# A change to a kernel

A Trainium2 kernel in Tile. Each change is traced through the code before it is run; then its result is given, and at the end why.

## The inputs

From the reference program:

~~~python
D_MODEL = 1024
BATCH = 1
SEQ = 1024
DEPTH = 2
GRID_W = 64
CTX_LEN = 256
HEAD_DIM = 64
FOURIER_GROUPS = 4
FOURIER_GROUP_CH = 64
FOURIER_W = FOURIER_GROUPS * FOURIER_GROUP_CH
G_HEADS = 8
G_KV = 2
G_GROUP = G_HEADS // G_KV
W_HEADS = 4
W_KV = 2
W_GROUP = W_HEADS // W_KV
WINDOW = 128
Q_BLOCK = 128
N_BRANCH = 3
SPLIT_SIZES = (FOURIER_W,
               G_HEADS * HEAD_DIM, G_KV * HEAD_DIM, G_KV * HEAD_DIM,
               W_HEADS * HEAD_DIM, W_KV * HEAD_DIM, W_KV * HEAD_DIM,
               N_BRANCH * D_MODEL)
IN_W = sum(SPLIT_SIZES)
ROPE_THETA = 10000.0
N_EXPERTS = 16
CAPACITY_FACTOR = 2
EXPERT_FF = D_MODEL
EPS = 1e-6
NEG_INF = -1e30
kernel_name = "hybrid_dit_fourier_gqa_window_ecmoe"
_drawn_inputs = setup_inputs
def setup_inputs(seed: int = 0) -> dict:
    key = jax.random.key(seed)
    ks = jax.random.split(key, 24)
    D, F, E = D_MODEL, EXPERT_FF, N_EXPERTS
    nrm = jax.random.normal
    f32 = jnp.float32
    return {
        "x": nrm(ks[0], (BATCH, SEQ, D), f32),
        "c": nrm(ks[1], (BATCH, D), f32),
        "ctx": nrm(ks[2], (BATCH, CTX_LEN, D), f32),
        "c_ctx": nrm(ks[3], (D,), f32),
        "w_ada": nrm(ks[4], (DEPTH, D, 6 * D), f32) * (0.5 * D ** -0.5),
        "b_ada": nrm(ks[5], (DEPTH, 6 * D), f32) * 0.01,
        "norm1_g": 1.0 + 0.05 * nrm(ks[6], (DEPTH, D), f32),
        "w_in": nrm(ks[7], (DEPTH, D, IN_W), f32) * D ** -0.5,
        "q_norm_g": 1.0 + 0.05 * nrm(ks[8], (DEPTH, HEAD_DIM), f32),
        "k_norm_g": 1.0 + 0.05 * nrm(ks[9], (DEPTH, HEAD_DIM), f32),
        "sink": 0.5 * nrm(ks[10], (DEPTH, W_HEADS), f32),
        "w_br_fourier": nrm(ks[11], (DEPTH, FOURIER_W, D), f32) * FOURIER_W ** -0.5,
        "w_br_global": nrm(ks[12], (DEPTH, G_HEADS * HEAD_DIM, D), f32) * (G_HEADS * HEAD_DIM) ** -0.5,
        "w_br_window": nrm(ks[13], (DEPTH, W_HEADS * HEAD_DIM, D), f32) * (W_HEADS * HEAD_DIM) ** -0.5,
        "w_out": nrm(ks[14], (DEPTH, D, D), f32) * D ** -0.5,
        "norm2_g": 1.0 + 0.05 * nrm(ks[15], (DEPTH, D), f32),
        "w_router": nrm(ks[16], (DEPTH, D, E), f32) * D ** -0.5,
        "w_gate_e": nrm(ks[17], (DEPTH, E, D, F), f32) * D ** -0.5,
        "w_up_e": nrm(ks[18], (DEPTH, E, D, F), f32) * D ** -0.5,
        "w_down_e": nrm(ks[19], (DEPTH, E, F, D), f32) * F ** -0.5,
        "final_g": 1.0 + 0.05 * nrm(ks[20], (D,), f32),
    }
def setup_inputs(seed=0):
    import zlib
    import numpy as np
    out = dict(_drawn_inputs(seed))
    spreads = {}
    factors = {'ctx': 3.194,
     'b_ada': 5.48,
     'norm1_g': 4.922,
     'q_norm_g': 8.0,
     'k_norm_g': 8.0,
     'sink': 8.0,
     'norm2_g': 3.54}
    for name, (base, spread) in spreads.items():
        noise = np.random.default_rng([zlib.crc32(name.encode()), seed]).standard_normal(out[name].shape)
        drawn = base * np.exp(spread * noise) if base else spread * noise
        out[name] = __import__('jax').numpy.asarray(drawn.astype(out[name].dtype))
    for name, factor in factors.items():
        out[name] = (out[name] * factor).astype(out[name].dtype)
    return out
~~~

## The kernel

This version passes the check below. Parts that the changes do not touch are left out, as marked.

~~~python
import itertools
import math
from contextlib import ExitStack
import numpy as np
import concourse.bass as bass
import concourse.tile as tile
from concourse import mybir
from concourse._compat import with_exitstack
F32 = mybir.dt.float32
F32R = mybir.dt.float32r
BF16 = mybir.dt.bfloat16
I32 = mybir.dt.int32
U32 = mybir.dt.uint32
AF = mybir.ActivationFunctionType
OP = mybir.AluOpType
# ... lines 16 to 18 left out
D = 1024
SEQ = 1024
CTX = 256
NE = 16
# ... lines 23 to 35 left out
C_SEL = 7296
# ... lines 37 to 41 left out
    hi = r(a)
    lo = r(a - hi)
# ... lines 44 to 82 left out
    for k0 in range(5):
# ... lines 84 to 89 left out
    for k0 in range(2):
# ... lines 91 to 96 left out
def f(ap):
    return ap.bitcast(F32)
# ... lines 99 to 101 left out
def hybrid_kernel(ctx, tc, x, c, ctxt, c_ctx, w_ada, b_ada, norm1_g, w_in, q_norm_g, k_norm_g,
# ... lines 103 to 105 left out
    V, S, G, PE, SP = nc.vector, nc.scalar, nc.gpsimd, nc.tensor, nc.sync
    if dbg is not None:
        V, S, G, PE, SP = (dbg.wrap(e) for e in (V, S, G, PE, SP))
    mark = dbg.mark if dbg is not None else (lambda *a: None)
    lab = dbg.lab if dbg is not None else (lambda *a: None)
# ... lines 111 to 113 left out
    misc = ctx.enter_context(tc.tile_pool(name="misc", bufs=1))
# ... lines 115 to 118 left out
    dp = ctx.enter_context(tc.tile_pool(name="dp", bufs=1, space=DRAM))
# ... lines 120 to 125 left out
            banks[name] = (bstack.enter_context(tc.tile_pool(name="ps" + name, bufs=bufs, space=PSUM)), n)
    def acc(name):
        pool, n = banks[name]
        return pool.tile([128, n], F32, name="acc" + name)
    def cut_main():
        cut(A=(2, 1024), T=(2, 512), C=(1, 512), O=(1, 512))
    def cut_attn():
        cut(S=(3, 512), T=(2, 512), O=(2, 512), X=(1, 512))
    placed = {}
    def reg(o, n, dt=F32):
        assert 0 <= o and o + n <= ASZ, (o, n)
        if (o, n, dt) not in placed:
            nm = f"a{o}_{n}_{'r' if dt == F32R else 'f'}"
            placed[o, n, dt] = nc.alloc_sbuf_tensor_at(nm, [128, n], dt, offset=slab + 4 * o).ap()
        return placed[o, n, dt]
    def regr(o, n):
        return reg(o, n, F32R)
    xd = dp.tile([SEQ, D], F32, name="xd")
    xcd = dp.tile([CTX, D], F32, name="xcd")
    hd = dp.tile([SEQ, D], F32, name="hd")
    hcd = dp.tile([CTX, D], F32, name="hcd")
# ... lines 147 to 152 left out
    ident = misc.tile([128, 128], F32, name="ident")
# ... lines 154 to 165 left out
    sinkb = misc.tile([128, 4], F32, name="sinkb")
# ... lines 167 to 172 left out
    aff48 = misc.tile([48, 512], F32, name="aff48")
    idxl = misc.tile([128, NE], I32, name="idxl")
    afl = misc.tile([128, NE], F32, name="afl")
    idxc = misc.tile([128, 4], I32, name="idxc")
    afc = misc.tile([32, NE], F32, name="afc")
    class Ring:
# ... lines 179 to 184 stand in the diff
            hi = regr(oh, kk * n).rearrange("p (k n) -> p k n", k=kk)
            raw = reg(ol, kk * n).rearrange("p (k n) -> p k n", k=kk)
            lo = regr(ol, kk * n).rearrange("p (k n) -> p k n", k=kk)
# ... lines 188 to 201 stand in the diff
        return ap.rearrange("(k p) n -> p k n", p=128)
    def mm3(*a):
        mm3_(PE, *a)
    def mm3_(PE, ps, lh, ll, rh, rl, start, stop):
        PE.matmul(ps, lhsT=lh, rhs=rh, start=start, stop=False)
        PE.matmul(ps, lhsT=lh, rhs=rl, start=False, stop=False)
# ... lines 208 to 213 stand in the diff
        return acc("T")
    def rsq(v, n, mean):
        V.tensor_scalar(v, v, mean, EPS, op0=OP.mult, op1=OP.add)
# ... lines 217 to 221 left out
        for _ in range(3):
# ... lines 223 to 234 left out
        pt = accT()
# ... lines 236 to 246 left out
    def ada(units, kk, raws, prods, accs, V=V, G=G, act=False):
# ... lines 248 to 252 left out
        def load():
            i = loaded[0]
            loaded[0] += 1
            if i < len(pieces):
                l, b, _, h = pieces[i]
                SP.dma_start(place(raws[i % len(raws)]),
                             kview(w_ada[l, 128 * kk * h:128 * kk * (h + 1), 512 * b:512 * b + 512]))
        def total(l, b, n, acc_):
            ps = accC()[0:n]
            for t, a in enumerate(acc_):
                hi, lo = t512(128, 512, F32R), t512(128, 512, F32R)
# ... lines 264 to 269 left out
        for _ in range(len(raws) - 1):
# ... lines 271 to 299 left out
        for _, d in due:
            total(*d)
    units1 = [(1, b, 2) for b in range(4)] + [(1, b, 1) for b in range(4, 12)]
    def ada_row(l, b, src, row, bg=None, n=2):
# ... lines 304 to 325 left out
    def ada_first(l, o):
# ... lines 327 to 341 left out
        for b in (0, 3, 1, 2):
            ps = accA()[0:34, 0:512]
            for k in range(8):
                if b < 3:
                    PE.matmul(ps[0:2], lhsT=c2[:, k], rhs=w[b, k // 4][:, k % 4], start=k == 0, stop=k == 7)
                else:
                    hi, lo = w[b, k // 4][k % 4 // 2]
# ... lines 349 to 363 left out
    def norm1(xt):
        nt = len(xt)
# ... lines 366 to 376 left out
    def modulate(xt, t, dst_hi, dst_lo, toff):
        nt = len(xt)
        for k in range(8):
# ... lines 380 to 386 left out
            hs = dst_hi[:, k, toff:toff + n]
# ... lines 388 to 390 left out
    def rope(ps, nh, C, Sn, dst, gain=None):
# ... lines 392 to 407 left out
    def head_rstd(ps, nh):
# ... lines 409 to 412 left out
        V.tensor_reduce(s, jk[:, :n].rearrange("p (h d) -> p h d", h=nh), axis=AX.X, op=OP.add)
        return rsq(s, nh, 1.0 / HD)
    wp = pairs([2048 * i for i in range(6)], 1024)
# ... lines 416 to 422 stand in the diff
    def layer_tables(l):
        SP.dma_start(gqk[:, 0], q_norm_g[l:l + 1, :].to_broadcast([128, 64]))
        SP.dma_start(gqk[:, 1], k_norm_g[l:l + 1, :].to_broadcast([128, 64]))
        SP.dma_start(sinkb, sink[l:l + 1, :].to_broadcast([128, 4]))
    def qtile(ps, blk, tile_i, isctx, kvonly):
        q = CQ if isctx else Q
        j = tile_i
        kj = j if isctx else j + 2
        if blk == 0:
            S.copy((FCB if isctx else FB)[:, j], ps[:, 0:256])
        if blk in (0, 1) and not kvonly:
# ... lines 434 to 449 left out
        if blk in (1, 2):
# ... lines 451 to 462 left out
            elif isctx:
                S.copy(dst, kp)
            else:
                rope(kp, 2, cs[:, j, 0], cs[:, j, 1], dst)
# ... lines 467 to 473 stand in the diff
            c0 = 512 * blk + (256 if kvonly else 0)
            n = 256 if kvonly else 512
            u = [wp.load(kview(w_in[l, 256 * i:256 * i + 256, c0:c0 + n]), 2, n) for i in range(4)]
            for j in range(nt):
# ... lines 478 to 488 stand in the diff
                    for _ in range(fills[0][2]):
                        next(fills[0][1], None)
                if j == 4 and blk == 2 and not isctx:
                    pre2()
            if blk == 1 and not isctx:
                pre2 = fourier_pre()
    def dft_pair(PE, po, YH, YL, yr, yi, cc, th, tl_, cr, ci):
        mm3_(PE, po, YH[:, yr, cc], YL[:, yr, cc], th[:, cr], tl_[:, cr], True, yi is None)
        if yi is not None:
            mm3_(PE, po, YH[:, yi, cc], YL[:, yi, cc], th[:, ci], tl_[:, ci], False, True)
    def dft_chan(PE, S, pf, bh, bl, XH, XL, a0, a1, sgn, ov, sc):
        pv = pf[:, :128 * (a1 - a0)].rearrange("p (a b) -> p a b", b=128)
# ... lines 501 to 504 left out
        S.activation(ov, pv, AF.Copy, scale=sc)
    def fourier_ctx(o):
        th, tl_ = regr(o, 512), regr(o + 512, 512)
        G.dma_start(th, consts[:, C_TCH:C_TCH + 512])
        G.dma_start(tl_, consts[:, C_TCL:C_TCL + 512])
        bh, bl = regr(o + 1024, 384), regr(o + 1408, 384)
        G.dma_start(bh, consts[:, C_BDH:C_BDH + 384])
        G.dma_start(bl, consts[:, C_BDL:C_BDL + 384])
        Y = reg(o + 1792, 512).rearrange("p (a n) -> p a n", a=2)
        YL = regr(o + 1792, 512).rearrange("p (a n) -> p a n", a=2)
        YH = regr(o + 2304, 512).rearrange("p (a n) -> p a n", a=2)
        XH = regr(o + 2816, 512).rearrange("p (a n) -> p a n", a=2)
        XL = regr(o + 3328, 512).rearrange("p (a n) -> p a n", a=2)
        FT = reg(o + 3840, 256)
        V.tensor_add(Y[:, 0], FCB[:, 0], FCB[:, 1])
        V.tensor_sub(Y[:, 1], FCB[:, 0], FCB[:, 1])
        S.copy(YH, Y)
        V.tensor_sub(YL, Y, f(YH))
        yield
# ... lines 524 to 530 stand in the diff
            yield
            dft_chan(PE, S, accT(), bh, bl, XH, XL, 0, 2, 1, FT.rearrange("p (b a) -> p a b", a=2), 1.0 / 128)
            SP.dma_start(odc[128 * ct:128 * ct + 128, :], FT)
            yield
    FYH = regr(0, 2048).rearrange("p (a n) -> p a n", a=8)
    FYL = regr(2048, 2048).rearrange("p (a n) -> p a n", a=8)
    def fourier_pre():
        AB = reg(0, 2048).rearrange("p (a n) -> p a n", a=8)
# ... lines 539 to 560 left out
    def fourier_lat(V, S, G, PE, bank):
# ... lines 562 to 567 left out
        def load(i):
            if i < len(jobs_):
                k0 = jobs_[i][1]
                th, tl_ = tabs[i] = regr(4096 + 768 * (i % 3), 384), regr(4480 + 768 * (i % 3), 384)
                G.dma_start(th, consts[:, C_TLH + 384 * k0:C_TLH + 384 * k0 + 384])
                G.dma_start(tl_, consts[:, C_TLL + 384 * k0:C_TLL + 384 * k0 + 384])
# ... lines 574 to 579 left out
        for i, (ct, k0) in enumerate(jobs_):
            cc = slice(128 * ct, 128 * ct + 128)
            yr, yi = ylist[k0]
            po = bank()[:, 0:256]
# ... lines 584 to 588 left out
            yield
            if k0 == 4:
                fv = FT.rearrange("p (b a) -> p a b", a=8)
                fm = fv[:, 7:4:-1, ::-1]
                for a0, a1, sgn, ov in ((0, 3, 1, fv[:, 0:3]), (3, 5, 1, fv[:, 3:5]), (1, 4, 2, fm)):
                    lab('four2', ct, a0)
                    dft_chan(PE, S, bank(), bh, bl, XH, XL, a0, a1, sgn, ov, 1.0 / 256)
                    if a0 != 1:
# ... lines 597 to 642 stand in the diff
        o = offs[cnt[name] % len(offs)]
        cnt[name] += 1
        return reg(o, n, dt)
    class Pin:
        def __init__(self, eng):
            self.eng = eng
# ... lines 649 to 656 stand in the diff
        last = -1
        for i in range(1, len(gs)):
            end = gs[i]["s0"] - 1
            early = gs[i - NQ]["s1"] + 1 if i >= NQ else 0
            b0 = min(max(early, int(n) - 2, last + 1), max(end - 2, early, last + 1))
            p3 = min(b0 + 1, max(end - 1, b0))
            n = max(n, p3 + 1)
            left = sum(w[i])
            lim = max(end - 4 + 1, p3 + 1)
            rt = max(rate, left / max(lim - n, 0.5))
            at = []
            for x in w[i]:
                at.append(min(int(n), max(end - 1, p3)))
                n += x / rt
            last = p3
            plan.append((b0, p3, at))
# ... lines 673 to 693 stand in the diff
            (b0, nb) = band
            g = dict(ty=ty, kv=kv, q=q, band=band, sink=sink_, masks=masks, dst=dst, row=row, col=col,
                     keys=[0, 1] + [2 + b0 + i for i in range(nb)])
            gs.append(g)
        if need_ctx:
# ... lines 699 to 708 left out
        for kv in range(2):
            if need_ctx:
                for j in range(2):
                    add(0, (kv,) * 4, CQ[:, j, 256 * kv:256 * kv + 256], (0, 0), False, {}, odc, 256 + 256 * kv, 128 * j)
# ... lines 713 to 731 stand in the diff
            g["m"] = st.tile([128, 4, 3], F32, name="m", bufs=4)
            g["us"] = units(g)
# ... lines 734 to 744 stand in the diff
            for h in range(4):
                us += [(h, 256 + 128 * b0 + 512 * i, min(512, 128 * nb - 512 * i)) for i in range((nb + 3) // 4)]
                us.append((h, 0, 256))
            return us
        def smax(g, u):
            lab('smax', g['i'], u)
# ... lines 751 to 757 stand in the diff
            pend[(ns[0] - 1) % 3] = g["a", u] = (a, lambda: rmax(g, u))
        def rmax(g, u):
            if ("a", u) not in g:
                return
            a, _ = g.pop(("a", u))
            lab('rmax', g['i'], u)
            h, k0, n = g["us"][u]
            V.tensor_reduce(g["m"][:, h, u % g["nu"]:u % g["nu"] + 1], a[:, :n], axis=AX.X, op=OP.max)
        def mdiag(g):
            lab('mdiag', g['i'])
            m = g["m"]
            for i in range(1, g["nu"]):
                V.tensor_max(m[:, :, 0], m[:, :, 0], m[:, :, i])
            if g["sink"]:
                V.tensor_max(m[:, :, 0], m[:, :, 0], sink8)
            g["mr"] = mrs[:, g["i"] % 6]
            V.tensor_copy(g["mr"], m[:, :, 0])
        def mrow(g):
            lab('mrow', g['i'])
            b = sbank()
            for h in range(4):
                PE.transpose(b[0:1, 128 * h:128 * h + 128], f(g["mr"])[:, h:h + 1], ident)
            S.copy(g["qm"][64:65], b[0:1])
        def scores(g, t):
            lab('scores', g['i'], t)
# ... lines 783 to 796 stand in the diff
                          rhs=maskb[:, 1 - mk][:, None, :].to_broadcast([128, 4, 128]),
                          start=False, stop=True, skip_group_check=True)
            p = ring("p", 512)
            S.activation(p, s, AF.Exp, scale=sc)
            g["p", t] = p
        def pv(g, t):
            lab('pv', g['i'], t)
            O, p = OB[g["i"] % 2], g.pop(("p", t))
            last = t == len(g["keys"]) - 1
            for h0, h1 in spans(g):
                c = slice(128 * h0, 128 * h1)
                PE.matmul(O[0:65, c], lhsT=VT[:, g["keys"][t], 2 * g["ty"] + g["kv"][h0], 0:65], rhs=p[:, c],
                          start=t == 0 and h0 == 0, stop=last, skip_group_check=True)
# ... lines 810 to 815 left out
        def outp(g):
            lab('outp', g['i'])
            u, O = ring("u", 512), OB[g["i"] % 2]
            S.copy(u[0:65], O[0:65])
            if g["sink"]:
                V.tensor_add(u[64:65], u[64:65], g["es"][64:65])
            d, c = g["dst"], slice(g["col"], g["col"] + 128)
            j, h0 = g["col"] // 128 + (8 if d is odc else 0), (g["row"] - 256) // 64
            g["rd"] = st.tile([16, 32], F32, name="rd", bufs=4)
            g["rdd"], row = [x[j, h0:h0 + 4].rearrange("h q -> (h q)") for x in (rdd, sdd)]
# ... lines 826 to 829 left out
        def recip(g):
            lab('recip', g['i'])
# ... lines 832 to 840 stand in the diff
        steps = [(g, t) for g in gs for t in range(len(g["keys"]))]
        acts = [[] for _ in range(len(steps) + 12)]
        n0 = 0
        for g in gs:
            g["s0"] = n0
            n0 += len(g["keys"])
            g["s1"] = n0 - 1
# ... lines 848 to 884 stand in the diff
                acts[min(b0 + 0, p3)].append(lambda g=g: prep2(g))
                acts[p3].append(lambda g=g: prep3(g))
                for u, n in enumerate(at):
                    acts[n].append(lambda g=g, u=u: smax(g, u))
                    first[n + 1].append(lambda g=g, u=u: rmax(g, u))
                md = min(at[-1] + 1, g["s0"] - 1)
                acts[md].append(lambda g=g: mdiag(g))
                acts[min(md + 1, g["s0"] - 1)].append(lambda g=g: mrow(g))
            if g["sink"]:
# ... lines 894 to 911 stand in the diff
        t = 1 if isctx else 0
# ... lines 913 to 927 stand in the diff
        def loads():
            def part(k0, k1):
                SP.dma_start(OR[:, k0:k1], odx[128 * k0:128 * k1, c0:c0 + N].rearrange("(k p) n -> p k n", p=128))
            part(0, 2)
            raw, hi, lo = reg(RW + 512, 512), regr(RW, 512), regr(RW + 512, 512)
            for p in (0, 32):
                SP.dma_start(raw[p:p + 6, :N].rearrange("p (j q) -> p j q", q=128),
# ... lines 935 to 938 left out
            for k in range(8):
# ... lines 940 to 942 left out
                if k >= 2:
                    rb = accT()[:, :N]
                    p, q = 32 * (k // 5), 128 * ((k - 2) % 3)
                    for h in (hi, lo):
                        PE.matmul(rb, lhsT=sel[p:p + 6, q:q + 128], rhs=h[p:p + 6, :N], start=h is hi, stop=h is lo)
                    V.tensor_mul(a, a, rb)
                S.copy(OH[:, k], a)
                V.tensor_sub(OL[:, k], a, f(OH[:, k]))
                yield
        def rows_in():
            SP.dma_start(g1b, modd[l][t:t + 1, 2048:3072].to_broadcast([128, 1024]))
# ... lines 954 to 968 stand in the diff
                    def gate(dt, k):
                        mm3(pss[dt][:, 0:N], wh[:, k, dd[dt]], wl[:, k, dd[dt]], HH[:, k], HL[:, k], k == 0, k == 7)
# ... lines 971 to 974 left out
                    for dt in range(2):
                        gp, bp = pss[dt][:, 0:N], pss[dt][:, 512:512 + N]
# ... lines 977 to 994 left out
        def out_proj(nxt):
            un = [wm.load(kview(w_out[l, :, 256 * db:256 * db + 256]), 8, 256) for db in range(2)]
            if nxt:
                nxt[0]()
                ld = nxt[1]()
            for db in range(4):
                dd = slice(256 * db, 256 * db + 256)
                wh, wl = un[db] if db < 2 else wm.load(kview(w_out[l, :, dd]), 8, 256)
# ... lines 1003 to 1015 left out
        def tail():
# ... lines 1017 to 1050 left out
        def soften(lg, i0, i1):
# ... lines 1052 to 1062 left out
            for i in range(n):
                PE.transpose(pt[0:NE, 128 * i:128 * i + 128], af[:, i], ident)
            V.tensor_copy(affdst[:, 128 * i0:128 * i1], pt[0:NE, :128 * n])
        def finish(wlast):
            late_ = [wlast.load(kview(w_out[l, :, 256 * db:256 * db + 256]), 8, 256) for db in (2, 3)] if isctx else None
# ... lines 1068 to 1074 stand in the diff
            def out(i, db):
                dd = slice(256 * db, 256 * db + 256)
                wh, wl = un[db]
                ps = accA()[:, 0:256]
                for k in range(8):
                    mm3(ps, MH[:, k, 128 * i:128 * i + 128], ML[:, k, 128 * i:128 * i + 128], wh[:, k], wl[:, k],
                        k == 0, k == 7)
                yt = t512(128, 512)[:, 0:256]
                V.tensor_mul(yt, ps, g1b[:, dd])
                V.tensor_add(xs[i][:, dd], xs[i][:, dd], yt)
            def p1(i):
                norm2((i,), s2, hs)
            def p2(i):
                route(i, lg, hs)
            def p3(i):
                soften(lg, i, i + 1)
            plan = ("02 03 00 01 p10 10 11 p20 12 13 p11 p30 p21 p31" if isctx else
                    "00 10 01 11 02 03 p10 12 13 p11 p20 20 21 p21 p30 22 23 p12 30 p31 31 p22 32 33 p13 p32 p23 p33")
            for z in plan.split():
                if z[0] == "p":
# ... lines 1095 to 1101 stand in the diff
            s = slice(8 * q, 8 * q + 8)
            V.max(out=v[:, s], in_=a)
            V.max_index(out=vi[:, s], in_max=v[:, s], in_values=a)
            if q < cap // 8 - 1:
                V.match_replace(out=a, in_to_replace=v[:, s], in_values=a, imm_value=-1.0)
            yield
# ... lines 1108 to 1121 left out
        pt = accT()
# ... lines 1123 to 1127 left out
    affc = misc.tile([NE, 256], F32, name="affc")
# ... lines 1129 to 1131 left out
        for _ in topk(affc, NE, 32, topc, PV):
            pass
        v, vf = topc[:, 0:32], topc[:, 64:96]
        pt = accT()
# ... lines 1136 to 1141 left out
    def gather(dst, src, idx, G=G):
        G.indirect_dma_start(out=dst, out_offset=None, in_=src,
                             in_offset=bass.IndirectOffsetOnAxis(ap=idx, axis=0))
    def scatter_add(dst, src, idx):
        G.indirect_dma_start(out=dst, out_offset=bass.IndirectOffsetOnAxis(ap=idx, axis=0),
                             in_=src, in_offset=None, compute_op=OP.add)
    def moe_lat(l):
# ... lines 1149 to 1153 left out
        raw = [reg(b + 1024, 1024)] * 2
# ... lines 1155 to 1160 left out
        def first(e):
# ... lines 1162 to 1164 left out
        for e in range(NE):
            i2 = e % 2
            gather(raw[i2], hd, idxl[:, e:e + 1])
            for q in range(2):
# ... lines 1169 to 1171 left out
                pv = pt.rearrange("p (k n) -> p k n", k=4)
# ... lines 1173 to 1208 left out
        t0 = 0
# ... lines 1210 to 1227 left out
        S.activation(jk, xsel, AF.Square, accum_out=ss)
        y = rsq(ss, 1, 1.0 / D)
        V.scalar_tensor_tensor(xsel, xsel, y, gf, op0=OP.mult, op1=OP.mult)
        G.indirect_dma_start(out=out[0], out_offset=bass.IndirectOffsetOnAxis(ap=idxl[:, NE - 1:NE], axis=0),
                             in_=xsel, in_offset=None)
# ... lines 1233 to 1238 left out
        raw = [reg(b + 2048 + 1024 * i, 1024) for i in range(2)]
# ... lines 1240 to 1242 left out
        X = [regr(b + 7168 + 2560 * i, 2560).rearrange("p (k n) -> p k n", k=8) for i in range(2)]
        ST = [regr(b + 12288, 2560).rearrange("p (k n) -> p k n", k=8)] * 2
        ada_o = [b + 14848 + 512 * i for i in range(5)]
        fill = ada(units1[6:], 1, ada_o[0:2], ada_o[2:3], ada_o[3:5],
                   Pin(V), Pin(G))
# ... lines 1248 to 1330 left out
        for _ in fill:
# ... lines 1332 to 1351 left out
    for l in range(2):
        need_ctx = l == 0
        xsrc = x[0] if l == 0 else xd
        csrc = ctxt[0] if l == 0 else xcd
# ... lines 1356 to 1371 left out
        for _ in norm1(ct):
# ... lines 1373 to 1376 left out
        for _ in modulate(ct, 1, CH, CL, 0):
# ... lines 1378 to 1380 left out
        def tokens_a():
            mark('n1', l)
            yield from na
            yield from modulate(xa, 0, LH, LL, 0)
            spill(0, LH, LL, 0, 512)
            xb.extend(rows(xsrc[768:1024, :], xo[0:2], G))
        def tokens_b():
            yield from norm1(xb)
# ... lines 1389 to 1394 stand in the diff
        for _ in ta:
# ... lines 1396 to 1404 stand in the diff
        fills = [iter(())] * 3
# ... lines 1406 to 1431 stand in the diff
            for n in range(3):
                at(n, lambda p=prev: steps(p, 1))
            at(3, lambda p=prev: steps(p, 99))
            fill = fills[i]
            for n in range(0 if i == 0 else 3, 10):
                at(n, lambda f_=fill, k=4 if i < 2 else 2: steps(f_, k))
            if i == len(chunks) - 1:
# ... lines 1439 to 1441 left out
            gates(hooks)
            if i + 1 < len(chunks):
                out_proj(chunks[i + 1])
                mark('tail', l, i)
                prev = tail()
            else:
                for _ in top:
                    pass
# ... lines 1450 to 1457 stand in the diff
            moe_both(l)
        else:
            for _ in topk(aff48[32:48], NE, 128, top48[32:48]):
                pass
# ... lines 1462 to 1464 left out
_INS = ['x', 'c', 'ctx', 'c_ctx', 'w_ada', 'b_ada', 'norm1_g', 'w_in', 'q_norm_g', 'k_norm_g', 'sink',
# ... lines 1466 to 1468 left out
def kernel(**inputs):
# ... lines 1470 to 1476 left out
    for name in _INS + ['consts']:
        a = make_consts() if name == 'consts' else _np.ascontiguousarray(inputs[name])
        arrays[f"in_{name}_dram"] = a
        args.append(nc.dram_tensor(f"in_{name}_dram", a.shape, _mybir.dt.from_np(a.dtype), kind="ExternalInput").ap())
    for i, (shape, dtype) in enumerate(_OUTS):
        dt = _mybir.dt.from_np(_np.dtype(dtype))
        args.append(nc.dram_tensor(f"out_{i}_dram", shape, dt, kind="ExternalOutput").ap())
# ... lines 1484 to 1488 left out
~~~

## The check

Each version is built for the chip and then run in the instruction-level simulator with its race detector on. The run must end, and the outputs must be finite and agree with the reference within bounds. A version can fail by a data race, a semaphore race, a deadlock, NaN or inf, wrong values, a read of memory that it has not written, or a refusal by the build. The simulator fills memory that was never written with NaN and refuses most reads of bytes that still belong to an earlier tile. Tile gives a tile its slot at its first write; tiles of one tag take their slots in the order in which the code first writes them, while other ready work may be reordered; a deadlock over slots is found when the kernel is built. The race detector takes semaphore waits and drains, with what follows from them, as order. Queue order serves between TensorE's matmuls and transposes, except in the row-tile case below; on another engine it does not order a compute instruction's write after an earlier compute instruction's read, whatever the distance. It also counts as data races, when nothing orders them, two engines on one PSUM bank and 32-partition quadrant, reads included; two matmuls from different row tiles of one tiling mode into one bank and quadrant; and two Pool instructions in which different Q7 cores both read or both write the same 16 partitions, the cores being counted from each operand's start partition. A wait on an engine's compute instruction covers its earlier compute instructions. Most reads of SBUF or PSUM bytes last written under another tensor's name are refused, padding included.

## Change 1, to the kernel above

~~~diff
--- before.py
+++ after.py
@@ -179,6 +179,11 @@
         def __init__(self, hi, lo, n):
             self.hi, self.lo, self.n, self.i = list(hi), list(lo), n, 0
         def load(self, src, kk, n, pool=0):
+            hi, lo, split = self.begin(src, kk, n, pool)
+            for _ in split:
+                pass
+            return hi, lo
+        def begin(self, src, kk, n, pool=0, V=V, S=S, G=G):
             assert kk * n <= self.n
             oh, ol = self.hi[self.i % len(self.hi)], self.lo[self.i % len(self.lo)]
             self.i += 1
@@ -188,14 +193,16 @@
             for dst, s in (src if isinstance(src, list) else [(slice(0, kk), src)]):
                 SP.dma_start(raw[:, dst], s)
             step = max(1, 1024 // n)
-            for k in range(0, kk, step):
-                c = slice(k, min(k + step, kk))
-                S.copy(hi[:, c], raw[:, c])
-                if k // step < pool:
-                    G.tensor_tensor(lo[:, c], raw[:, c], f(hi[:, c]), op=OP.subtract)
-                else:
-                    V.tensor_sub(lo[:, c], raw[:, c], f(hi[:, c]))
-            return hi, lo
+            def split():
+                for k in range(0, kk, step):
+                    c = slice(k, min(k + step, kk))
+                    S.copy(hi[:, c], raw[:, c])
+                    if k // step < pool:
+                        G.tensor_tensor(lo[:, c], raw[:, c], f(hi[:, c]), op=OP.subtract)
+                    else:
+                        V.tensor_sub(lo[:, c], raw[:, c], f(hi[:, c]))
+                    yield
+            return hi, lo, split()
     def pairs(offs, n):
         return Ring(offs, [o + n for o in offs], n)
     def kview(ap):
@@ -208,6 +215,8 @@
         PE.matmul(ps, lhsT=ll, rhs=rh, start=False, stop=stop)
     def accA():
         return acc("A")
+    def accP():
+        return acc("O")
     def accC():
         return acc("C")
     def accT():
@@ -416,7 +425,7 @@
     O_Q, O_V, O_K, O_F, O_FC, O_CQ, O_H = 12288, 18432, 23552, 26112, 28160, 28672, 30208
     Q = reg(O_Q, 6144).rearrange("p (j n) -> p j n", j=8)
     CQ = reg(O_CQ, 1536).rearrange("p (j n) -> p j n", j=2)
-    VT = reg(O_V, 5120).rearrange("p (j h n) -> p j h n", j=10, h=4)
+    VT = reg(O_V, 2640).rearrange("p (j h n) -> p j h n", j=10, h=4)
     KZ = reg(O_K, 2560).rearrange("p (j n) -> p j n", j=10)
     FB = reg(O_F, 2048).rearrange("p (j n) -> p j n", j=8)
     FCB = reg(O_FC, 512).rearrange("p (j n) -> p j n", j=2)
@@ -467,7 +476,7 @@
             h0 = 2 * (blk - 1)
             vv = vp.rearrange("p (h d) -> p h d", h=2)
             S.copy(VT[:, kj, h0:h0 + 2, 0:64], vv)
-    def project(l, hh, hl, nt, isctx, kvonly, fills=()):
+    def project(l, hh, hl, nt, isctx, kvonly, fills=(), front=None):
         fills = list(fills)
         done = 0
         for blk in ((1, 2) if kvonly else (0, 1, 2)):
@@ -478,11 +487,13 @@
                 while fills and fills[0][0] <= done:
                     for _ in fills.pop(0)[1]:
                         pass
-                ps = accA()
+                ps = accP()
                 for k in range(8):
                     wh, wl = u[k // 2]
                     mm3(ps[:, 512 - n:512], hh[:, k, 128 * j:128 * j + 128], hl[:, k, 128 * j:128 * j + 128],
                         wh[:, k % 2], wl[:, k % 2], k == 0, k == 7)
+                    if front and blk == 2 and j >= 4:
+                        next(front, None)
                 qtile(ps[:, 0:512], blk, j, isctx, kvonly)
                 done += 1
                 if fills:
@@ -524,7 +535,7 @@
         for ct in range(2):
             cc = slice(128 * ct, 128 * ct + 128)
             for k0 in range(2):
-                po = acc("C" if k0 else "O")[:, 0:256]
+                po = acc("S")[:, 0:256]
                 dft_pair(PE, po, YH, YL, k0, None, cc, th, tl_, slice(256 * k0, 256 * k0 + 256), None)
                 S.copy(XH[:, k0], po)
                 V.tensor_sub(XL[:, k0], po, f(XH[:, k0]))
@@ -597,46 +608,62 @@
                         yield
                 SP.dma_start(od[128 * ct:128 * ct + 128, :], FT)
                 yield
-    KS = [O_H + 2560 * i for i in range(4)]
+    O_VF, O_L = O_V + 2640, O_H + 8192
     KT = {}
     def k2fill(n):
         return consts[0:64, None, C_K2:C_K2 + 128].to_broadcast([64, n, 128])
-    def build_k(ty, slots, V, S, G, PE, banks_):
-        hl = [(regr(o, 1280), regr(o + 1280, 1280)) for o in slots]
+    def places(parts):
+        ps = [(k0, n, regr(o, n)) for k0, n, o in parts]
+        def at(k, n):
+            for k0, m, ap in ps:
+                if k0 <= k and k + n <= k0 + m:
+                    return ap[:, k - k0:k - k0 + n]
+            raise AssertionError((k, n))
+        at.parts = ps
+        return at
+    for kv in range(2):
+        KT[0, kv] = [places([(0, 256, O_VF + 512 * kv + 256 * i)] +
+                            [(256 + 512 * m, 512, O_H + 1024 * (4 * kv + 2 * i + m)) for m in range(2)]) for i in range(2)]
+        KT[1, kv] = [places([(0, 1280, O_L + 1280 * (2 * kv + i))]) for i in range(2)]
+    def build_k(ty, V, S, G, PE, bank):
         for kv in range(2):
-            KT[ty, kv] = hl[kv]
-            G.dma_start(hl[kv][1][64:128].rearrange("p (a n) -> p a n", n=128), k2fill(10))
-        parts = [(pt, t0, t1) for pt, (t0, t1) in zip(banks_, ((0, 4), (4, 8), (8, 10)))]
-        for pt, t0, t1 in parts:
+            for _, n, ap in KT[ty, kv][1].parts:
+                G.dma_start(ap[64:128].rearrange("p (a n) -> p a n", n=128), k2fill(n // 128))
+        todo = []
+        for t0, t1 in ((2, 6), (6, 10), (0, 2)):
+            n, d = 128 * (t1 - t0), 128 * t0
+            box = []
+            def split(n=n, d=d, box=box):
+                if not box:
+                    return
+                pt = box.pop()
+                lab('bk', ty)
+                for kv in range(2):
+                    hi, a = KT[ty, kv][0](d, n), slice(64 * kv, 64 * kv + 64)
+                    S.copy(hi[0:64], pt[a, :n])
+                    if ty == 0:
+                        V.tensor_copy(hi[64:128], pt[a, :n])
+                    else:
+                        S.copy(hi[64:128], pt[a, :n])
+                for kv in range(2):
+                    a = slice(64 * kv, 64 * kv + 64)
+                    V.tensor_sub(KT[ty, kv][1](d, n)[0:64], pt[a, :n], f(KT[ty, kv][0](d, n)[a]))
+            pt = bank(split)
+            box.append(pt)
             lab('bk', ty)
             for t in range(t0, t1):
                 PE.transpose(pt[:, 128 * (t - t0):128 * (t - t0) + 128], KZ[:, t, 128 * ty:128 * ty + 128], ident)
+            todo.append(split)
+            yield
+            if len(todo) > 1:
+                todo[-2]()
+                yield
+        todo[-1]()
         yield
-        for kv in range(2):
-            hi, lo = hl[kv]
-            a = slice(64 * kv, 64 * kv + 64)
-            for pt, t0, t1 in parts:
-                lab('bk', ty)
-                n, d = 128 * (t1 - t0), slice(128 * t0, 128 * t1)
-                S.copy(hi[0:64, d], pt[a, :n])
-                if ty == 0:
-                    V.tensor_copy(hi[64:128, d], pt[a, :n])
-                else:
-                    S.copy(hi[64:128, d], pt[a, :n])
-            yield
-        for kv in range(2):
-            hi, lo = hl[kv]
-            a = slice(64 * kv, 64 * kv + 64)
-            for pt, t0, t1 in parts:
-                lab('bk', ty)
-                n, d = 128 * (t1 - t0), slice(128 * t0, 128 * t1)
-                V.tensor_sub(lo[0:64, d], pt[a, :n], f(hi[a, d]))
-            yield
-    A_O = O_H + 10240
-    RINGS = {"p": [A_O, A_O + 512, A_O + 5120, A_O + 5632] + [10752 + 512 * i for i in range(3)],
-             "es": [O_K, O_K + 512, A_O + 1024], "u": [O_K + 1536, O_K + 2048],
-             "qs": [O_F, O_F + 512, O_F + 1024, A_O + 4096],
-             "qm": [O_F + 1536, O_FC, A_O + 4608, O_K + 1024]}
+    RINGS = {"p": [O_H + 512 + 1024 * i for i in range(7)],
+             "es": [O_L + 5120 + 512 * i for i in range(3)], "u": [O_K + 1536, O_K + 2048],
+             "qs": [O_VF + 1024, O_F, O_F + 512, O_F + 1024],
+             "qm": [O_VF + 1536, O_F + 1536, O_FC, O_K + 1024]}
     cnt = {k: 0 for k in RINGS}
     def ring(name, n, dt=F32):
         offs = RINGS[name]
@@ -649,8 +676,8 @@
         def __getattr__(self, name):
             fn = getattr(self.eng, name)
             return lambda *a, **k: tc.keep_in_program_order(fn(*a, **k))
-    def attention(l, need_ctx):
-        attend(need_ctx, *(Pin(e) for e in (V, S, G, PE)))
+    def attention(need_ctx):
+        return attend(need_ctx, *(Pin(e) for e in (V, S, G, PE)))
     def pace(gs, w):
         plan, n, have = [None], 0.0, 0.0
         rate = 1.05 * sum(map(sum, w[1:])) / gs[-1]["s0"]
@@ -673,21 +700,14 @@
         return plan
     NQ = len(RINGS["qs"])
     def attend(need_ctx, V, S, G, PE):
-        cut_attn()
         def qmfill(o):
             G.dma_start(regr(o, 512)[64:128].rearrange("p (a n) -> p a n", n=128), k2fill(4))
-        for o in RINGS["qm"][0:3]:
-            qmfill(o)
-        X = acc("X")
-        SB = [acc("S") for _ in range(3)]
+        X, SB, ST, OB = [], [], [], []
+        cnt.update(dict.fromkeys(cnt, 0))
         ns = [0]
-        ST = [acc("T") for _ in range(2)]
-        OB = [acc("O") for _ in range(2)]
         sc = HD ** -0.5
         sink8 = st.tile([128, 4], F32, name="sink8")
         junk = st.tile([128, 1], F32, name="junk")
-        V.tensor_scalar_mul(sink8, sinkb, 1.0 / sc)
-        G.memset(VT[:, :, :, 64:65], 1.0)
         nst = [0]
         gs = []
         def add(ty, kv, q, band, sink_, masks, dst, row, col):
@@ -713,19 +733,21 @@
             for j in range(8):
                 add(0, (kv,) * 4, Q[:, j, 256 * kv:256 * kv + 256], (0, 8), False, {}, od, 256 + 256 * kv, 128 * j)
         pend = [None] * 3
-        def sbank():
+        def sbank(reader=None):
             i = ns[0] % 3
             ns[0] += 1
             if pend[i]:
                 pend[i][1]()
                 pend[i] = None
+            if reader:
+                pend[i] = (SB[i], reader)
             return SB[i]
         def spans(g):
             return ((0, 4),) if g["kv"][0] == g["kv"][3] else ((0, 2), (2, 4))
         def prep(g):
             lab('prep', g['i'])
             for h in range(4):
-                PE.transpose(X[0:64, 128 * h:128 * h + 128], g["q"][:, 64 * h:64 * h + 64], ident)
+                PE.transpose(X[0][0:64, 128 * h:128 * h + 128], g["q"][:, 64 * h:64 * h + 64], ident)
             qs = ring("qs", 512, F32R)
             qm = ring("qm", 512, F32R)
             g["qs"], g["qm"] = qs, qm
@@ -734,11 +756,11 @@
             g["nu"] = len(g["us"]) // 4
         def prep2(g):
             lab('prep', g['i'])
-            S.copy(g["qs"][0:64], X[0:64])
-            S.copy(g["qm"][0:64], X[0:64])
+            S.copy(g["qs"][0:64], X[0][0:64])
+            S.copy(g["qm"][0:64], X[0][0:64])
         def prep3(g):
             lab('prep', g['i'])
-            V.tensor_sub(g["qs"][64:128], X[0:64], f(g["qs"][0:64]))
+            V.tensor_sub(g["qs"][64:128], X[0][0:64], f(g["qs"][0:64]))
         def units(g):
             b0, nb = g["band"]
             us = []
@@ -751,7 +773,7 @@
             h, k0, n = g["us"][u]
             a = sbank()
             mk = [(m, 256 + 128 * kt - k0) for kt, m in g["masks"].items()] if k0 else []
-            PE.matmul(a[:, :n], lhsT=g["qs"][:, 128 * h:128 * h + 128], rhs=KT[g["ty"], g["kv"][h]][0][:, k0:k0 + n],
+            PE.matmul(a[:, :n], lhsT=g["qs"][:, 128 * h:128 * h + 128], rhs=KT[g["ty"], g["kv"][h]][0](k0, n),
                       start=True, stop=not mk)
             for i, (m, c) in enumerate(mk):
                 PE.matmul(a[:, c:c + 128], lhsT=identb, rhs=maskb[:, m], start=False, stop=i == len(mk) - 1)
@@ -783,14 +805,13 @@
             s = ST[nst[0] % 2]
             nst[0] += 1
             kt = g["keys"][t]
-            k = slice(128 * kt, 128 * kt + 128)
             mk = g["masks"].get(kt - 2) if kt >= 2 else None
             sp = spans(g)
             for h0, h1 in sp:
                 kh, k2 = KT[g["ty"], g["kv"][h0]]
                 c = slice(128 * h0, 128 * h1)
-                PE.matmul(s[:, c], lhsT=kh[:, k], rhs=g["qs"][:, c], start=h0 == 0, stop=False, skip_group_check=True)
-                PE.matmul(s[:, c], lhsT=k2[:, k], rhs=g["qm"][:, c], start=False,
+                PE.matmul(s[:, c], lhsT=kh(128 * kt, 128), rhs=g["qs"][:, c], start=h0 == 0, stop=False, skip_group_check=True)
+                PE.matmul(s[:, c], lhsT=k2(128 * kt, 128), rhs=g["qm"][:, c], start=False,
                           stop=mk is None, skip_group_check=True)
             if mk is not None:
                 PE.matmul(s.rearrange("p (h n) -> p h n", h=4), lhsT=identb,
@@ -832,9 +853,10 @@
             V.reciprocal(g["rd"], g["rd"])
             SP.dma_start(g["rdd"].rearrange("(a b) -> a b", b=32), g["rd"])
         mix = []
-        for off, part in ((0.9, [g for g in gs if len(g["keys"]) == 2]),
-                          (0.8, [g for g in gs if 2 < len(g["keys"]) <= 5]), (0.5, [g for g in gs if len(g["keys"]) > 5])):
-            mix += [((k + off) / len(part), len(mix) + k, g) for k, g in enumerate(part)]
+        for off, end, part in ((0.9, 1.0, [g for g in gs if len(g["keys"]) == 2]),
+                               (1.3, 0.6, [g for g in gs if 2 < len(g["keys"]) <= 5]),
+                               (0.5, 1.0, [g for g in gs if len(g["keys"]) > 5])):
+            mix += [(end * (k + off) / len(part), len(mix) + k, g) for k, g in enumerate(part)]
         gs = [g for _, _, g in sorted(mix, key=lambda z: z[:2])]
         for i, g in enumerate(gs):
             g["i"] = i
@@ -848,37 +870,8 @@
         plan = pace(gs, [[n / 512 for _, _, n in units(g)] for g in gs])
         first = [[] for _ in acts]
         for i, g in enumerate(gs):
-            nu = len(units(g))
             if i == 0:
-                fill = fourier_lat(V, S, G, PE, sbank)
-                next(fill)
-                t0 = g["ty"]
-                S.activation(junk, sink8[:, 0:1], AF.Exp)
-                bk = build_k(t0, KS[0:2], V, S, G, PE, ST + OB)
-                next(bk)
-                prep(g)
-                prep2(g)
-                prep3(g)
-                next(bk)
-                if t0:
-                    next(bk)
-                bk1 = build_k(1 - t0, KS[2:4], V, S, G, PE, [OB[1]] + SB[1:])
-                for u in range(nu):
-                    smax(g, u)
-                    if u == 3 and not t0:
-                        next(bk)
-                    if u in (4, 8 - 2 * t0):
-                        next(bk)
-                    if u % 3 == 2 and u > 3:
-                        next(fill)
-                    rmax(g, u)
-                for _ in bk:
-                    pass
-                mdiag(g)
-                mrow(g)
-                for _ in bk1:
-                    pass
-                qmfill(RINGS["qm"][3])
+                assert g["ty"] == 0 and len(g["keys"]) == 10
             else:
                 b0, p3, at = plan[i]
                 acts[b0].append(lambda g=g: prep(g))
@@ -894,18 +887,76 @@
                 acts[g["s1"]].append(lambda g=g: esum(g))
             acts[g["s1"] + 4].append(lambda g=g: outp(g))
             acts[g["s1"] + 9].append(lambda g=g: recip(g))
-        for n in range(len(steps) + 12):
-            if n < len(steps):
-                scores(*steps[n])
-            for x in first[n] + acts[n]:
-                x()
-            if n % 2 == 2 - 1:
-                next(fill, None)
-            if 3 <= n < len(steps) + 3:
-                pv(*steps[n - 3])
+        g0 = gs[0]
+        def front():
+            X.append(acc("X"))
+            SB.extend(acc("S") for _ in range(3))
+            V.tensor_scalar_mul(sink8, sinkb, 1.0 / sc)
+            G.memset(VT[:, :, :, 64:65], 1.0)
+            qmfill(RINGS["qm"][0])
+            bk = build_k(0, V, S, G, PE, sbank)
+            next(bk)
+            prep(g0)
+            yield
+            prep2(g0)
+            next(bk)
+            yield
+            prep3(g0)
+            for _ in bk:
+                yield
+            for u in range(len(units(g0))):
+                smax(g0, u)
+                yield
+                if u:
+                    rmax(g0, u - 1)
+            rmax(g0, u)
+            mdiag(g0)
+            yield
+            yield
+            mrow(g0)
+            yield
+        def main(hooks):
+            ST.extend(acc("T") for _ in range(2))
+            OB.extend(acc("O") for _ in range(2))
+            S.activation(junk, sink8[:, 0:1], AF.Exp)
+            for o in RINGS["qm"][1:3]:
+                qmfill(o)
+            fill = fourier_lat(V, S, G, PE, sbank)
+            next(fill)
+            bk1 = build_k(1, V, S, G, PE, sbank)
+            kind1 = max(g["s1"] for g in gs if g["ty"] == 1)
+            assert min(g["s0"] for g in gs if g["ty"] == 1) >= 20
+            for n in range(len(steps) + 4):
+                if n < len(steps):
+                    scores(*steps[n])
+                for x in first[n] + acts[n]:
+                    x()
+                if 1 <= n <= 7:
+                    next(bk1, None)
+                if n == 8:
+                    qmfill(RINGS["qm"][3])
+                if n > 8 and n % 2 == 1:
+                    next(fill, None)
+                if n == kind1 + 6:
+                    hooks["stage"](G)
+                if n == max(kind1 + 12, len(steps) - 30):
+                    for _ in fill:
+                        pass
+                    ld = hooks["weights"](V, S)
+                    next(ld)
+                if n >= len(steps) - 12:
+                    next(ld, None)
+                if 3 <= n < len(steps) + 3:
+                    pv(*steps[n - 3])
+            for _ in ld:
+                pass
+            return [x for a in acts[len(steps) + 4:] for x in a]
+        return front(), main
     O_XS, O_P4 = 12288, 16384
     wm = Ring([0, 9216], [3072, 6144], 3072)
-    sel = regr(46080, 384)
+    O_HH, O_RW = O_L, O_P4 + 16384
+    O_GB = O_RW + 3072
+    sel = regr(O_RW + 5120, 384)
     def merge(l, ci, src, dst, h2d, isctx, affdst):
         N = 256 if isctx else 512
         nt = N // 128
@@ -913,15 +964,15 @@
         c0 = 0 if isctx else 512 * ci
         odx = odc if isctx else od
         rdx = rdd[8:10] if isctx else rdd[4 * ci:4 * ci + 4]
-        HH, HL, OH, OL, MH, ML = (regr(O_P4 + 4096 * i, 8 * N).rearrange("p (k n) -> p k n", k=8) for i in range(6))
-        RW = O_P4 + 24576
+        HH, HL, OH, OL, MH, ML = (regr(o, 8 * N).rearrange("p (k n) -> p k n", k=8)
+                                  for o in [O_HH, O_HH + 4096] + [O_P4 + 4096 * i for i in range(4)])
+        RW, GB = O_RW, O_GB
         SG = RW + 1024
-        GB = SG + 2048
         xs = [reg(O_XS + 1024 * i, 1024) for i in range(nt)]
         g1b, G2b = reg(GB, 1024), reg(GB + 1024, 1024)
         s2b = g1b
-        OR = reg(O_P4 + 12288, 8 * N).rearrange("p (k n) -> p k n", k=8)
-        def stage():
+        OR = reg(O_P4 + 4096, 8 * N).rearrange("p (k n) -> p k n", k=8)
+        def stage(G=G):
             for k in range(0, 8, 2):
                 G.dma_start(HH[:, k:k + 2], hTd[ci][0][:, k:k + 2])
                 G.dma_start(HL[:, k:k + 2], hTd[ci][1][:, k:k + 2])
@@ -954,15 +1005,25 @@
             SP.dma_start(G2b, modd[l][t:t + 1, 4096:5120].to_broadcast([128, 1024]))
             for i in range(nt):
                 SP.dma_start(xs[i], src[c0 + 128 * i:c0 + 128 * i + 128, :])
+        def piece(n):
+            dp_, b = n // 3, n % 3
+            wb, kb = ((w_br_fourier, 2), (w_br_global, 4), (w_br_window, 2))[b]
+            g0 = 1536 + 1024 * b + 256 * dp_
+            return [(slice(0, 8), kview(w_in[l, :, g0:g0 + 256])),
+                    (slice(8, 8 + kb), kview(wb[l, :, 256 * dp_:256 * dp_ + 256]))], 8 + kb, 256, 1 if isctx else 0
+        early = []
+        def weights(V, S):
+            ld = [wm.begin(*piece(n), V=V, S=S) for n in range(2)]
+            yield
+            for hi, lo, split in ld:
+                early.append((hi, lo))
+                yield from split
         def gates(hooks):
             for dp_ in range(4):
-                cc = slice(256 * dp_, 256 * dp_ + 256)
                 m32 = [reg(SG + 1024 + 512 * dt, 512)[:, :N] for dt in range(2)]
                 k0 = 0
-                for b, (wb, kb) in enumerate(((w_br_fourier, 2), (w_br_global, 4), (w_br_window, 2))):
-                    g0 = 1536 + 1024 * b + 256 * dp_
-                    wh, wl = wm.load([(slice(0, 8), kview(w_in[l, :, g0:g0 + 256])),
-                                      (slice(8, 8 + kb), kview(wb[l, :, cc]))], 8 + kb, 256, 1 if isctx else 0)
+                for b, kb in enumerate((2, 4, 2)):
+                    wh, wl = early.pop(0) if early else wm.load(*piece(3 * dp_ + b))
                     dd = [slice(128 * dt, 128 * dt + 128) for dt in range(2)]
                     pss = [accA() for _ in range(2)]
                     last = 3 * dp_ + b == 11
@@ -1068,7 +1129,7 @@
             un = [wm.load(kview(w_out[l, :, 256 * db:256 * db + 256]), 8, 256) for db in (0, 1)]
             un += late_ or [wlast.load(kview(w_out[l, :, 256 * db:256 * db + 256]), 8, 256) for db in (2, 3)]
             s2 = reg(RW, 1024)
-            hs = [reg(O_P4 + 12288 + 1024 * i, 1024) for i in range(nt)]
+            hs = [reg(O_P4 + 4096 + 1024 * i, 1024) for i in range(nt)]
             SP.dma_start(s2, modd[l][t:t + 1, 3072:4096].to_broadcast([128, 1024]))
             SP.dma_start(wrt_, kview(w_router[l]))
             lg = acc("O")
@@ -1095,7 +1156,7 @@
                     (p1, p2, p3)[int(z[1]) - 1](int(z[2]))
                 else:
                     out(int(z[0]), int(z[1]))
-        return stage, loads, rows_in, gates, out_proj, tail, finish
+        return stage, loads, rows_in, gates, out_proj, tail, finish, weights
     def topk(a, np_, cap, vv, V=V):
         v, vi, vf = vv[:, 0:cap], vv[:, cap:2 * cap].bitcast(U32), vv[:, 2 * cap:3 * cap]
         for q in range(cap // 8):
@@ -1389,6 +1450,8 @@
             yield from modulate(xb, 0, LH, LL, 512)
             spill(1, LH, LL, 512, 512)
         mark('projc', l)
+        cut_attn()
+        front, attn = attention(need_ctx)
         wp.i = 0 if need_ctx else 4
         ta = tokens_a()
         project(l, CH, CL, 2, True, not need_ctx, [(99, ta, 1)])
@@ -1396,9 +1459,18 @@
             pass
         mark('proj', l)
         project(l, LH, LL, 8, False, False,
-                [(4, tokens_b(), 3)] + ([(10, fourier_ctx(19456), 1)] if need_ctx else []))
+                [(4, tokens_b(), 3)] + ([(10, fourier_ctx(19456), 1)] if need_ctx else []), front)
+        for _ in front:
+            pass
         mark('attn', l)
-        attention(l, need_ctx)
+        chunks = [merge(l, ci, xsrc, xd, hd, False, aff48[32 * ci:32 * ci + 16, :]) for ci in range(2)]
+        if need_ctx:
+            chunks.append(merge(l, 2, csrc, xcd, hcd, True, affc))
+        def ahead(G):
+            chunks[0][0](G)
+            for p in (0, 32):
+                G.dma_start(sel[p:p + 6], consts[0:6, C_SEL:C_SEL + 384])
+        late = attn({"stage": ahead, "weights": chunks[0][7]})
         if stop == (l, "attn"):
             return
         cut_main()
@@ -1406,26 +1478,20 @@
         if l == 0:
             todo = [(0, b, 2) for b in (4, 5, 8, 9, 6, 7, 10, 11)] + units1[:6]
             fills = [ada(u, 2, [O_XS + 1024 * i for i in range(2)], [O_XS + 1024 * i for i in range(2, 4)],
-                         [44032 + 512 * i for i in range(4)], act=True)
+                         [O_GB + 512 * i for i in range(4)], act=True)
                      for u in (todo[:8], todo[8:], [])]
         top = topk(aff48, 48, 128, top48) if need_ctx else topk(aff48[0:16], NE, 128, top48[0:16])
-        chunks = [merge(l, ci, xsrc, xd, hd, False, aff48[32 * ci:32 * ci + 16, :]) for ci in range(2)]
-        if need_ctx:
-            chunks.append(merge(l, 2, csrc, xcd, hcd, True, affc))
         def steps(g, n):
             for _ in range(n):
                 next(g, None)
-        for p in (0, 32):
-            G.dma_start(sel[p:p + 6], consts[0:6, C_SEL:C_SEL + 384])
-        chunks[0][0]()
         prev = iter(())
-        for i, (_, _, rows_in, gates, out_proj, tail, finish) in enumerate(chunks):
+        for i, (_, _, rows_in, gates, out_proj, tail, finish, _) in enumerate(chunks):
             mark('merge', l, i)
             hooks = [lambda: None] * 12
             if i == 0:
                 ld = chunks[0][1]()
                 steps(ld, 2)
-                hooks[0] = lambda: steps(ld, 99)
+                hooks[0] = lambda: (steps(ld, 99), [x() for x in late])
             def at(n, *fs):
                 old = hooks[n]
                 hooks[n] = lambda: (old(), [g() for g in fs])
@@ -1450,8 +1516,8 @@
                 if need_ctx:
                     route_lat()
                 mark('finish', l)
-                finish(Ring([26624, 30720], [34816, 38912], 2048) if need_ctx else
-                       Ring([O_P4, O_P4 + 2048], [O_P4 + 4096, O_P4 + 6144], 2048))
+                finish(Ring([O_HH + 2048, O_HH + 6144], [O_P4 + 10240, O_P4 + 14336], 2048) if need_ctx else
+                       Ring([O_HH, O_HH + 2048], [O_HH + 4096, O_HH + 6144], 2048))
         mark('route', l)
         if need_ctx:
             mark('moe', l)
~~~

### Trace

1. The hunks in order.
   - `Ring.load` is split into `begin` (DMA only) plus a `split` generator.
   - `accP` uses PSUM tag "O".
   - VT shrinks to 2640 columns.
   - `project` takes `front`, stepped inside the k loop for blk 2, j >= 4.
   - `fourier_ctx` moves to tag "S".
   - KT becomes `places(...)` at O_VF, O_H and O_L; `build_k` works through `sbank` with readers.
   - RINGS move.
   - `attend` becomes `front()` and `main(hooks)`; the mix and loop bounds change.
   - The merge layout moves (O_HH, O_RW, O_GB, `sel`); `piece` and `weights` are added.
   - The finish rings move; the driver calls `cut_attn` before the projections and passes `late` to merge.

2. `Ring.begin`: the defaults `V=V, S=S, G=G` are read in a class body inside the kernel function, where those names exist. `load` drains `split`, so old callers see the same instructions. `piece(n)` returns `(src, kk, n, pool)`, which matches `begin(*piece(n), V=V, S=S)`.

3. PSUM: `cut_attn` gives S 3, T 2, O 2, X 1, eight 2 KiB banks. `accP` is [128, 512]; the projection writes `ps[:, 512 - n:512]`, which fits one bank. `fourier_ctx` takes four S tiles, each read before its successor but two; `SB` takes its three afterwards. `OB` and `ST` are taken in `main`, after the last projection tile. Whether a left-out line of `norm1` or `modulate` uses tag "A" or "C" cannot be seen.

4. VT: 10 * 4 * 66 = 2640. Writes cover columns 0:64, the memset 64:65, and pv reads 0:65, so the pad is never read. Does `fourier_ctx(19456)` overlap? VT j takes 264 columns, so kj = 3 spans 19224..19488, over `th` at 19456. `tokens_b` is drained before tile 4, so the five work steps of `fourier_ctx` follow tiles 4 to 8, and the `th` reads end with tile 7. kj = 3 is written at tile 9. No overlap in time; the later KT context parts at 21072 follow in blk 2.

5. KT[0]: the latent parts sit at O_H + 1024*s, 512 wide, s = 0..7. If LH is [8, 1024] at O_H (its definition is left out), that is tokens 0..511 of each k. `front` starts after the first matmuls of j = 4, and j >= 4 reads tokens 512 and up, so live bytes are untouched. `build_k` asks (256, 512), (768, 512), (0, 256); smax asks (256, 512), (768, 512), (0, 256); scores ask 128 at a time. Every request lies in one part and reads under the name that wrote it: rows 0:64 and 64:128 of hi by `split`, lo rows 64:128 by the K2 DMA. Global K comes from blk 1 and the context pass, both earlier.

6. The ring places.
   - p: O_H + 512 + 1024*i, i < 7, the odd halves, first used in `main`. The eighth odd half, 37888..38400, is left for `sel` (O_RW + 5120 = 37888, 384 wide).
   - qs[0] 22096..22608 and qm[0] 22608..23120 are below O_K = 23552.
   - KT[1] takes O_L..O_L+5120, es to O_L+6656. O_L is LL if it follows LH, and only `main` writes here.

7. Front by hand. First trip: transposes of KZ tiles 2..5 into SB[0], then `prep(g0)`. Second: `prep2`, and tiles 6..9 into SB[1]. Then the first split, tiles 0..1, the remaining two splits, and only after `for _ in bk` the g0 units. `mrow(g0)` follows `qmfill` of qm[0], so row 64 keeps the maxima. Leftover trips are drained by `for _ in front`.

8. KT[1] in `main`: `next(bk1, None)` comes after the acts of n = 1..7. Its six pieces are: transposes A, B; split A; transposes C; split B; split C at n = 6. Can a window unit read context columns before split C? The mix keys put full (0.031), full (0.094), window (0.0975) first, so the window group is index 2, s0 = 20, and the assert holds exactly. In `pace`, group 1 has b0 = 0, p3 = 1, n = 2, rt = 10/4 = 2.5, and twelve units over n = 2..5, ending at 6.0. Group 2 starts near 6.0 with 0.5-wide units at a rate near 1, so its unit 1, `(h, 0, 256)`, falls at n = 6, in the acts before the sixth `next`. That looks like a read before the write.

9. Correction to step 8: `sbank(reader)` also stores the split in `pend`, and reuse of the bank calls it. Transposes C are issued at the end of n = 4. Group 1 then calls `sbank` for units 9, 10 and 11 at n = 5; the third returns to C's bank and runs `pend[i][1]()`. Should unit 9 round down into n = 4, group 2's unit 0 is the third call. Both precede unit 1's matmul. The later explicit call meets an empty `box` and returns. Split A and B run no later than n = 5, so unit 0 is covered as well. Layer 1 has rate 1.05 and the same placement.

10. qm[3] is O_K + 1024, inside KZ. KZ's last read is n = 4. Group 3 has b0 = 7, so `prep2` writes rows 0:64 at n = 7, `qmfill` rows 64:128 at n = 8, and its `mrow` comes after its units from about n = 9. The u ring begins at the first `outp`, n = 13. Both follow the KZ reads.

11. The stage at `kind1 + 6` writes HH and HL over O_L..O_L+8192. The last window group reads KT[1] up to pv at kind1 + 3 and es in `outp` at kind1 + 4, run earlier. Its acts at kind1 + 9 are `recip`, which touches `rd`, not es. Tile tracks these as write-after-read, so the DMA waits.

12. `weights` takes wm slots 0..12288. It is called after `for _ in fill`, so the Fourier tables and FYH are finished with, and no ring is left below 12288. It has six split pieces (10 rows in steps of 4, 12 in steps of 4), all run by the `next(ld, None)` calls before `for _ in ld`. `gates` pops `early` twice and then loads piece 2, matching the slot alternation.

13. The loop stops at len + 4. The last pv is n = len + 2 and the last `outp` len + 3, inside; only `recip` stays in `late`. Does chunk 0's `loads`, stepped before `late`, read a missing reciprocal? Late groups have s1 >= len - 5: the last global one (kv 1, j = 7) and, in layer 0, a context group. These belong to `rdd[4:8]` and `rdd[8:10]`; chunk 0 reads `rdd[0:4]`. The others run after hook 0.

14. Merge layout: OH, OL, MH, ML take 16384..32768, RW 32768, SG to 35840, GB to 37888, then `sel`, then HH at 38400. No overlap. OR and `hs` still coincide with OL; the ada buffers move to O_GB as before. For the context finish, O_HH + 2048, + 6144 and O_P4 + 10240, + 14336 are the unused upper halves of HH, HL, MH, ML. For layer 1 the ring uses HH and HL after gates.

15. Weighing: no fault stands. The riskiest access is the window smax of context keys at n = 6, closed by `pend[i][1]()` in `sbank`. Doubt remains over unseen buffer placements and PSUM tags in left-out lines. Forecast: the version is expected to pass.

Verdict before the run: it passes the check (chance of passing: 77 in 100).

### Result

The version passed the check. It also gave the right result on a Trainium2 chip.

## Why change 1 passed

A near version read memory that it had not written, or went out of bounds:

~~~text
RuntimeError: Attempt to read data for sbuf tensor a26112_2048_f_108 (id: 30) accessed memory that's potentially conflicting with
  - a26624_512_r_2497 (line 139, id: 383)
~~~

From that version to this one:

~~~diff
--- before.py
+++ after.py
@@ -704,4 +704,5 @@
             G.dma_start(regr(o, 512)[64:128].rearrange("p (a n) -> p a n", n=128), k2fill(4))
         X, SB, ST, OB = [], [], [], []
+        cnt.update(dict.fromkeys(cnt, 0))
         ns = [0]
         sc = HD ** -0.5
~~~

The weakest place is the start of layer 1. `front()` runs `prep(g0)` inside the projection, from tile j = 4 of block 2, while `FB` at 26112 is still needed: `pre2()` runs only after that tile. Of the `"qs"` slots only the first, `O_VF + 1024` = 22096, lies outside `FB`; `O_F`, `O_F + 512` and `O_F + 1024` lie inside it. So the first group must draw slot 0 in both layers. `cnt` outlives a layer, and `cnt.update(dict.fromkeys(cnt, 0))` sets it back.

The near version lacks only that line. Its refused read names `a26112_2048_f`, which is `FB`, and `a26624_512_r`, which is `O_F + 512`, slot 2, under the F32R name that `ring("qs", 512, F32R)` gives. That fits layer 0 leaving a count of 2 modulo 4: 20 global groups are printed, the rest of the `add` calls are left out. The reader is likely `pre2()`, whose body is also left out.

The deciding rule, that most reads of bytes last written under another name are refused, comes from the check and the message. Before the change `attend` drew its slots after the projection, when `FB` had been used, so any starting `"qs"` slot served.

The trace in hindsight. The trace never reached the line that keeps layer 1 right. Step 6 calls `qs[0]` and `qm[0]` the places below `O_K`, and step 7 says "`mrow(g0)` follows `qmfill` of qm[0]"; both assume that every layer starts at slot 0. `cnt.update` is not mentioned, and step 15 names another access as riskiest.

Step 11 is false: "reads KT[1] up to pv at kind1 + 3". `pv` reads `VT` and `p`; the last KT[1] read is in `scores`, at kind1. The conclusion stands, since the stage comes at kind1 + 6.

Steps 8 and 9 hold on recount. Steps 3 and 6 rested on left-out lines: other users of tags "A" and "C", and LL at `O_L`. The pass settles both doubts for this build.

To carry over. When a change moves a ring's first draw earlier, to where some of its slots still hold live data, check the ring's counter at the start of every layer, not only the first.
